# A change to a kernel

A Trainium2 kernel in raw Bass. Each change is traced through the code before it is run; then its result is given, and at the end why.

## The inputs

From the reference program:

~~~python
D_MODEL = 1024
BATCH = 1
SEQ = 256
DEPTH = 2
HEAD_DIM = 64
MOBA_HEADS = 8
SWA_HEADS = 8
SWA_KV_HEADS = 2
MOBA_WIDTH = MOBA_HEADS * HEAD_DIM
SWA_WIDTH = SWA_HEADS * HEAD_DIM
SWA_KV_WIDTH = SWA_KV_HEADS * HEAD_DIM
MIX_WIDTH = MOBA_WIDTH + SWA_WIDTH
IN_WIDTH = 3 * MOBA_WIDTH + SWA_WIDTH + 2 * SWA_KV_WIDTH
MOBA_BLOCK = 256
MOBA_TOPK = 3
MOBA_Q_CHUNK = 32
SWA_WINDOW = 128
D_FF = -(-8 * D_MODEL // (3 * 256)) * 256
ROPE_THETA = 10000.0
EPS = 1e-6
NEG_INF = -1e30
SPLIT_OFFSETS = [MOBA_WIDTH, 2 * MOBA_WIDTH, 3 * MOBA_WIDTH,
                 3 * MOBA_WIDTH + SWA_WIDTH, 3 * MOBA_WIDTH + SWA_WIDTH + SWA_KV_WIDTH]
kernel_name = "hymba_moba_swa_sink_sandwich_trunk"
_drawn_inputs = setup_inputs
def setup_inputs(seed: int = 0) -> dict:
    key = jax.random.key(seed)
    ks = jax.random.split(key, 16)
    f32 = jnp.float32
    def nrm(k, shape, scale):
        return jax.random.normal(k, shape, f32) * scale
    def gain(k, width):
        return 1.0 + 0.05 * jax.random.normal(k, (DEPTH, width), f32)
    return {
        "x": jax.random.normal(ks[0], (BATCH, SEQ, D_MODEL), f32),
        "w_in": nrm(ks[1], (DEPTH, D_MODEL, IN_WIDTH), D_MODEL ** -0.5),
        "b_in": nrm(ks[2], (DEPTH, IN_WIDTH), 0.02),
        "w_out": nrm(ks[3], (DEPTH, MIX_WIDTH, D_MODEL), MIX_WIDTH ** -0.5),
        "g_attn_pre": gain(ks[4], D_MODEL),
        "g_attn_post": gain(ks[5], D_MODEL),
        "g_moba_out": gain(ks[6], MOBA_WIDTH),
        "g_swa_out": gain(ks[7], SWA_WIDTH),
        "attn_sinks": nrm(ks[8], (DEPTH, SWA_HEADS), 0.5),
        "g_ffn_pre": gain(ks[9], D_MODEL),
        "g_ffn_post": gain(ks[10], D_MODEL),
        "w_gate": nrm(ks[11], (DEPTH, D_MODEL, D_FF), D_MODEL ** -0.5),
        "w_up": nrm(ks[12], (DEPTH, D_MODEL, D_FF), D_MODEL ** -0.5),
        "w_down": nrm(ks[13], (DEPTH, D_FF, D_MODEL), D_FF ** -0.5),
    }
def setup_inputs(seed=0):
    import zlib
    import numpy as np
    out = dict(_drawn_inputs(seed))
    spreads = {}
    factors = {'attn_sinks': 3.348}
    for name, (base, spread) in spreads.items():
        noise = np.random.default_rng([zlib.crc32(name.encode()), seed]).standard_normal(out[name].shape)
        drawn = base * np.exp(spread * noise) if base else spread * noise
        out[name] = __import__('jax').numpy.asarray(drawn.astype(out[name].dtype))
    for name, factor in factors.items():
        out[name] = (out[name] * factor).astype(out[name].dtype)
    return out
~~~

## The kernel

This version passes the check below. Parts that the changes do not touch are left out, as marked.

~~~python
from contextlib import ExitStack
import concourse.bass as bass
from concourse import mybir
F32 = mybir.dt.float32
F32R = mybir.dt.float32r
BF16 = mybir.dt.bfloat16
ACT = mybir.ActivationFunctionType
ALU = mybir.AluOpType
AX = mybir.AxisListType
P = 128
D = 1024
T = 2
SEQ = P * T
HEAD = 64
# ... lines 15 to 19 left out
BANK = 512
# ... lines 21 to 23 left out
MOBA, SWA = 0, 1
# ... lines 25 to 37 left out
KF_OWN = 20
# ... lines 39 to 41 left out
EARLY = {0: ((0, 2), (2, 4), (4, 8)), 1: ((0, 2), (2, 4))}
# ... lines 43 to 47 left out
def before(b, slots=SLOTS):
# ... lines 49 to 68 left out
        self.at = {n: i for i, n in enumerate(self.names)}
# ... lines 70 to 76 left out
    def done(self, L, name):
        return L * self.n + self.at[name] + 1
HOLDS = [[] for _ in range(8)]
# ... lines 80 to 98 left out
HOLDS[6] += [("ht", 0, 0, 0), ("qk", 0, 0), ("qk", 1, 0), ("qk", 0, 1), ("qk", 1, 1), ("qk", 2, 0), ("qk", 2, 1),
             ("qk", 3, 0), ("qk", 3, 1), ("mix", SWA, 0), ("mix", SWA, 1), ("mix", MOBA, 0), ("mix", MOBA, 1),
             ("ht", 1, 0, 0)]
HOLDS[7] += [("ht", 0, 1, 0), ("pv", SWA, 0), ("pv", SWA, 1), ("pv", MOBA, 0), ("pv", MOBA, 1), ("ht", 1, 1, 0)]
BANK_OF = {name: b for b in range(8) for name in HOLDS[b]}
def trunk(nc, x_in, b_in, g_attn_pre, g_attn_post, g_moba, g_swa, sinks_in,
          g_ffn_pre, g_ffn_post, w_blocks, cos_in, sin_in, xT_first_in, xT_second_in, out):
    depth = b_in.shape[0]
    with ExitStack() as ctx:
        def sb(name, shape, dt=F32):
            return ctx.enter_context(nc.sbuf_tensor(name, shape, dt))
        def sem(name):
            return ctx.enter_context(nc.semaphore(name))
        x = sb("x", [P, T, D])
        actT = {s: sb("actT_" + s, [P, D // P, SEQ], F32R) for s in "hl"}
        fT = {s: sb("fT_" + s, [P, KF_OWN, SEQ], F32R) for s in "hl"}
        raw = sb("raw", [P, RAW, BLOCK])
        w = {s: sb("w_" + s, [P, SLOTS, BLOCK], F32R) for s in "hl"}
# ... lines 117 to 120 left out
        work = sb("work", [P, 11, BANK])
        stage = work[:, 0, :]
        roped = {(ci, t): work[:, 1 + (T * ci + t - T) % 3, :] for ci in range(1, 4) for t in range(T)}
        probs = work[:, 4:6, :]
        probsT = work[:, 6:8, :]
        o = [work[:, 8 + t, :] for t in range(T)]
        roped.update({(0, t): o[t][:, 0:KV] for t in range(T)})
        rope_tmp = work[:, 10, :]
        y = [work[:, 0:2, :], work[:, 4:6, :]]
        work_row = work[:].rearrange("p a n -> p (a n)")
        xT_row = [work_row[:, 4 * BANK - D // P:4 * BANK + D], work_row[:, 4 * BANK + D:4 * BANK + 2 * D]]
        xT = [work_row[:, 4 * BANK + t * D:4 * BANK + (t + 1) * D].rearrange("p (k n) -> p k n", n=P) for t in range(T)]
        gT = work_row[:, 4 * BANK - D // P:4 * BANK]
        still = work[:, 9, :].bitcast(BF16)
        silu = [work[:, 6 + t, :] for t in range(T)]
        f = [work[:, 8 + t, :] for t in range(T)]
        squares = [work[:, 2 + t, :] for t in range(T)]
        crossed = [work[:, 4 + t, :] for t in range(T)]
# ... lines 139 to 143 left out
        cos = sb("cos", [P, T, HEAD // 2])
        sin = sb("sin", [P, T, HEAD // 2])
# ... lines 146 to 156 left out
        junk = [[silu[t].bitcast(BF16) for t in range(T)], [rope_tmp.bitcast(BF16)] * T]
        bank = [ctx.enter_context(nc.psum_tensor(f"bank{b}", [P, BANK], F32)) for b in range(8)]
        x_in_done = [sem(f"x_in_done{t}") for t in range(T)]
        xT_in_done = [sem(f"xT_in_done{t}") for t in range(T)]
        still_ready = sem("still_ready")
        part_in = {(b, p): sem(f"part_in{b}_{p}") for b in EARLY for p in range(len(EARLY[b]) - 1)}
# ... lines 163 to 179 left out
        full = [sem(f"full{b}") for b in range(8)]
# ... lines 181 to 184 left out
        squares_x = sem("squares_x")
# ... lines 186 to 203 left out
        dve_step = sem("dve_step")
        HELD = [Order(names) for names in HOLDS]
        RAW_IN = [Order([b for b in range(NB) if slot(b, RAW) == n]) for n in range(RAW)]
        USED = Order([b for b in range(NB) if not completes(b, T - 1)])
        tiles = [(ph, t) for ph in range(2) for t in range(T)]
        X_READY, ROWS, SQ_X, R_X, R_Y = (Order(tiles) for _ in range(5))
        SQ_Y = Order([(ph, t, c) for ph, t in tiles for c in range(2)])
# ... lines 211 to 219 stand in the diff
        SINK_ARG, SINK_EXP = Order([0, 1]), Order([0, 1])
        HIT = Order([("ht", 0, 0, 0), ("ht", 0, 0, 1), ("ht", 0, 1, 0), ("ht", 0, 1, 1), ("mix", SWA, 0),
                     ("mix", SWA, 1), ("mix", MOBA, 0), ("mix", MOBA, 1), ("ht", 1, 0, 0), ("ht", 1, 0, 1),
                     ("ht", 1, 1, 0), ("ht", 1, 1, 1)])
        F_PARTS = Order([(c, t) for c in range(FFN_CHUNKS) for t in range(T)])
        def transposed(name):
            if name[0] == "ht":
                return actT, 4 * name[3], 4, name[2]
            if name[0] == "mix":
# ... lines 229 to 241 left out
        def early_cols(b, p):
            n = BLOCKS[b][4]
            return slice(EARLY[b][p][0] * n, EARLY[b][p][1] * n)
        def tokens(t):
            return slice(t * P, (t + 1) * P)
# ... lines 247 to 250 left out
        def _(sp):
            def place_free(sem, count):
                sp.wait_ge(sem, count)
                sp.sem_inc(places_free, 1)
            def load_block(L, b, wait=True):
                r = slot(b, RAW)
                if wait:
                    place_free(lo_ready, L * NB + before(b, RAW) + 1)
                sp.dma_start(raw[:, r, :], w_blocks[L, b]).then_inc(raw_in[r], 16)
            def load_bias(L, ci):
                col, n = PROJ_COLS[ci]
                sp.dma_start(bias[:, ci % 2, 0:n], broadcast(b_in[L, col:col + n], n)).then_inc(bias_in[ci % 2], 16)
            def load_sinks(L):
                sp.dma_start(sinks[:].rearrange("p j i -> p (j i)"), broadcast(sinks_in[L], HEADS)
                             ).then_inc(sinks_loaded, 16)
            def projected(L, ci, t):
                name = ("proj", ci, t)
                place_free(drained[BANK_OF[name]], HELD[BANK_OF[name]].done(L, name) + 1)
            def load_part(b, p):
# ... lines 270 to 285 stand in the diff
                for b in range(RAW + 1, NB):
                    load_block(L, b)
                    if b == 6:
                        place_free(rows_ready, ROWS.done(L, (0, 1)))
                        sp.dma_start(gain_a[:, 0:GROUP], broadcast(g_moba[L], GROUP)).then_inc(gain_a_in, 16)
                        sp.dma_start(gain_a[:, GROUP:D], broadcast(g_swa[L], GROUP)).then_inc(gain_a_in, 16)
                        sp.dma_start(gain_b[:], broadcast(g_attn_post[L], D)).then_inc(gain_b_in, 16)
# ... lines 293 to 301 left out
                    if b == 15:
                        projected(L, 4, 1)
                        sp.dma_start(gain_ffn, broadcast(g_ffn_pre[L], D)).then_inc(gain_ffn_in, 16)
                    if b == 24:
                        place_free(x_ready, X_READY.done(L, (0, 1)))
                        sp.dma_start(gain_b[:], broadcast(g_ffn_post[L], D)).then_inc(gain_b_in, 16)
                if L < depth - 1:
                    following = L + 1
                    place_free(rows_ready, ROWS.done(L, (1, 1)))
                    sp.dma_start(gain_a[:], broadcast(g_attn_pre[following], D)).then_inc(gain_a_in, 16)
# ... lines 312 to 314 left out
                    for b in range(RAW + 1):
                        load_block(following, b)
            sp.wait_ge(x_ready, X_READY.done(depth - 1, (1, 0)))
            sp.dma_start(out[0, tokens(0), :], x[:, 0, :]).then_inc(out_done, 16)
            for c in range(2):
                sp.wait_ge(half_ready, c + 1)
                cols = slice(c * BANK, (c + 1) * BANK)
                sp.dma_start(out[0, tokens(1), cols], x[:, 1, cols]).then_inc(out_done, 16)
            sp.wait_ge(out_done, 16 * 3)
        @block.gpsimd
        def _(pool):
# ... lines 326 to 328 left out
            for t in range(T):
                for half in range(2):
                    b = BANK_OF["ht", 0, t, half]
                    HELD[b].tick(("ht", 0, t, half))
                    pool.sem_inc(full[b], 1)
# ... lines 334 to 352 left out
            def link(L, ins):
                n_step[0] += 1
                ins.then_inc(pool_step, 1)
                pool.wait_ge(pool_step, n_step[0])
            def rms_x(L, ph, t):
                pool.wait_ge(squares_x, SQ_X.done(L, (ph, t)))
                nc.gpsimd.tensor_tensor(ss_x[:, t:t + 1], ss_x[:, t:t + 1], eps, ALU.add).then_inc(eps_added, 1)
                pool.wait_ge(eps_added, R_X.done(L, (ph, t)))
                nc.gpsimd.tensor_tensor(rstd_x[:, t:t + 1], ss_x[:, t:t + 1], minus_half, ALU.pow
                                        ).then_inc(rstd_x_ready, 1)
                R_X.tick((ph, t))
            def rms_y(L, ph, t):
                pool.wait_ge(squares_y, SQ_Y.done(L, (ph, t, 0)))
                link(L, nc.gpsimd.tensor_tensor(ss_y[:, t, 0:1], ss_y[:, t, 0:1], eps, ALU.add))
                pool.wait_ge(squares_y, SQ_Y.done(L, (ph, t, 1)))
# ... lines 368 to 370 left out
                R_Y.tick((ph, t))
            def rms_o(L, g, t):
                b = BANK_OF["pv", g, t]
                pool.wait_ge(drained[b], HELD[b].done(L, ("pv", g, t)) + 1)
# ... lines 375 to 378 left out
            def exchange(L, c, t):
# ... lines 380 to 383 left out
                for i in range(4):
                    for j in range(4):
                        ins = nc.gpsimd.tensor_copy(crossed[t][32 * j:32 * j + 32, i * n:(i + 1) * n],
                                                    squares[t][32 * i:32 * i + 32, j * n:(j + 1) * n])
                ins.then_inc(crossed_in[t], 1)
# ... lines 389 to 411 left out
        def _(act):
            def hi(L, b, wait=True):
                r = slot(b, RAW)
                act.wait_ge(raw_in[r], RAW_IN[r].done(L, b) * 16)
                last = before(b)
                if last < 0 and completes(last % NB, T - 1):
                    pass
                elif completes(last % NB, T - 1):
                    name = completes(last, T - 1)[-1]
                    act.wait_ge(full[BANK_OF[name]], HELD[BANK_OF[name]].done(L, name))
                elif wait:
                    act.wait_ge(block_used, USED.done(L, last % NB) + (USED.n if last >= 0 else 0))
                nc.scalar.activation(w["h"][:, slot(b), :], raw[:, r, :], ACT.Copy).then_inc(hi_ready, 1)
            def hi_early(b, p):
                cols = early_cols(b, p)
                act.wait_ge(part_in.get((b, p), raw_in[b]), 16)
                nc.scalar.activation(w["h"][:, b, cols], raw[:, b, cols], ACT.Copy
                                     ).then_inc(hi_part.get((b, p), hi_ready), 1)
            def hiT_early(t, half):
                if half == 0:
                    act.wait_ge(xT_in_done[t], 16)
                for k in range(4 * half, 4 * half + 4):
                    nc.scalar.activation(actT["h"][:, k, tokens(t)], xT[t][:, k, :], ACT.Copy, scale=gT[:, k:k + 1]
                                         ).then_inc(hiT_first[t], 1)
            def after(L, b):
                for c in freed_by(b):
                    hi(L, c)
            def hiT(L, name):
                b = BANK_OF[name]
                dst, k, nk, t = transposed(name)
                act.wait_ge(full[b], HELD[b].done(L, name))
                nc.scalar.activation(dst["h"][:, k:k + nk, tokens(t)],
                                     bank[b][:, 0:nk * P].rearrange("p (k n) -> p k n", k=nk), ACT.Copy
                                     ).then_inc(hiT_ready, 1)
                HIT.tick(name)
            def hi_f(L, c, t):
                act.wait_ge(crossed_in[t], f_count(L, c))
                nc.scalar.activation(f_part("h", c, t), f_view(c, t), ACT.Copy).then_inc(f_hi_ready, 1)
                F_PARTS.tick((c, t))
            def sum_x(L, ph, t):
                into = junk[ph][t] if (L, ph) != (0, 0) else work[:, t, :].bitcast(BF16)
                nc.scalar.activation(into, x[:, t, :], ACT.Square, scale=D ** -0.5,
                                     accum_out=ss_x[:, t:t + 1]).then_inc(squares_x, 1)
                SQ_X.tick((ph, t))
            def sum_y(L, ph, t, halves=(0, 1)):
                for c in halves:
                    name = ("down" if ph else "out", t, c)
                    b = BANK_OF[name]
                    act.wait_ge(full[b], HELD[b].done(L, name))
                    nc.scalar.activation(y[t][:, c, :], bank[b][:], ACT.Square, scale=D ** -0.5,
                                         accum_out=ss_y[:, t, c:c + 1]).then_inc(squares_y, 1)
                    SQ_Y.tick((ph, t, c))
            def keep_qk(L, ci, t):
                b = BANK_OF["qk", ci, t]
                act.wait_ge(full[b], HELD[b].done(L, ("qk", ci, t)))
                dst = (kT[SWA], qT[SWA], kT[MOBA], qT[MOBA])[ci]
                n = dst.shape[1]
                nc.scalar.activation(dst[:, :, tokens(t)], bank[b][:, 0:n * P].rearrange("p (i n) -> p i n", i=n),
                                     ACT.Copy).then_inc(drained[b], 1)
            def exps(L, g, r):
# ... lines 472 to 474 left out
                for j in range(2):
                    if (g, r) != (SWA, 0):
                        pg, pr = rounds[rounds.index((g, r)) - 1]
                        act.wait_ge(full[4 + j], HELD[4 + j].done(L, ("pt", pg, pr, j)))
                    for n, i in enumerate(pairs):
                        last = nc.scalar.activation(probs[:, j, n * keys:(n + 1) * keys],
                                                    bank[4 + j][:, n * keys:(n + 1) * keys], ACT.Exp,
# ... lines 482 to 484 left out
            def keep_probsT(L, g, r):
                for j in range(2):
                    act.wait_ge(full[4 + j], HELD[4 + j].done(L, ("pt", g, r, j)))
                    if (g, r) != (SWA, 0):
                        pg, pr = rounds[rounds.index((g, r)) - 1]
                        if j == 0 or pr == 1:
                            act.wait_ge(probsT_used, PV.done(L, (pg, pr, j)))
                        else:
                            act.wait_ge(full[7], HELD[7].done(L, ("pv", pg, ROUNDS[pr][0])))
                    nc.scalar.activation(probsT[:, j, :], bank[4 + j][:], ACT.Copy).then_inc(drained[4 + j], 1)
# ... lines 495 to 498 left out
            def sum_o(L, g, t):
                b = BANK_OF["pv", g, t]
                act.wait_ge(o_ready, O_READY.done(L, (g, t)))
                nc.scalar.activation(bank[b][:], o[t], ACT.Square, scale=GROUP ** -0.5, accum_out=ss_o[:, t:t + 1]
                                     ).then_inc(drained[b], 1)
            def silus(L, c, t):
                n = min(BANK, FF - c * BANK)
                b = BANK_OF["gate", c, t]
                act.wait_ge(full[b], HELD[b].done(L, ("gate", c, t)))
                if c == 0:
                    act.wait_ge(rstd_x_ready, R_X.done(L, (1, t)))
                else:
                    bu = BANK_OF["up", c - 1, t]
# ... lines 512 to 534 stand in the diff
                    keep_qk(L, 0, 0)
                    keep_qk(L, 1, 0)
                    after(L, 1)
                    after(L, 2)
                else:
                    hiT(L, ("ht", 0, 1, 0))
                    hiT(L, ("ht", 0, 1, 1))
                    keep_qk(L, 0, 0)
                    keep_qk(L, 1, 0)
                    after(L, 0)
                    after(L, 1)
                    after(L, 2)
                exps(L, SWA, 0)
                sink_exps(L, 0)
                keep_qk(L, 0, 1)
# ... lines 550 to 557 stand in the diff
                exps(L, SWA, 2)
                sink_exps(L, 1)
# ... lines 560 to 567 stand in the diff
                hiT(L, ("mix", SWA, 0))
                keep_probsT(L, MOBA, 0)
                after(L, 7)
                exps(L, MOBA, 1)
                hiT(L, ("mix", SWA, 1))
# ... lines 573 to 575 left out
                hiT(L, ("mix", MOBA, 0))
# ... lines 577 to 581 left out
                hiT(L, ("mix", MOBA, 1))
# ... lines 583 to 620 left out
                if L < depth - 1:
                    hi(L + 1, 0)
# ... lines 623 to 626 left out
                    hi(L + 1, 1)
                    hi(L + 1, 2)
                sum_y(L, 1, 1)
                if L < depth - 1:
                    hi(L + 1, 3)
# ... lines 632 to 634 left out
        def _(dve):
            PER_LAYER = 20
            n_step = [0]
            def link(L, ins):
                n_step[0] += 1
                ins.then_inc(dve_step, 1)
# ... lines 641 to 645 left out
            def after(L, b):
                for c in freed_by(b):
                    lo(L, c)
            def lo_early(b, p):
                cols = early_cols(b, p)
                if (b, p) in hi_part:
                    dve.wait_ge(hi_part[b, p], 1)
                else:
                    dve.wait_ge(hi_ready, b + 1)
                nc.vector.tensor_tensor(w["l"][:, b, cols], raw[:, b, cols], w["h"][:, b, cols].bitcast(F32),
                                        ALU.subtract).then_inc(lo_part.get((b, p), lo_ready), 1)
# ... lines 657 to 662 left out
            def loT(L, name):
                b = BANK_OF[name]
                dst, k, nk, t = transposed(name)
                dve.wait_ge(hiT_ready, HIT.done(L, name))
                nc.vector.tensor_tensor(dst["l"][:, k:k + nk, tokens(t)],
                                        bank[b][:, 0:nk * P].rearrange("p (k n) -> p k n", k=nk),
                                        dst["h"][:, k:k + nk, tokens(t)].bitcast(F32), ALU.subtract
                                        ).then_inc(drained[b], 1)
            def scale_rows(L, ph, t):
                if ph == 0:
# ... lines 673 to 675 left out
                gain = gain_ffn if ph else gain_a[:]
# ... lines 677 to 679 left out
            def project(L, ci, t):
                b = BANK_OF["proj", ci, t]
                n = PROJ_COLS[ci][1]
                if t == 0:
                    dve.wait_ge(bias_in[ci % 2], (L * (3 - ci % 2) + ci // 2 + 1) * 16)
                if ci == 0:
                    dve.wait_ge(rstd_x_ready, R_X.done(L, (0, t)))
                dve.wait_ge(full[b], HELD[b].done(L, ("proj", ci, t)))
                dst = v[MOBA][:, t, :] if ci == 4 else stage
                if ci < 4 and (L, ci, t) != (0, 0, 0):
                    dve.wait_ge(rotated, turned(L, (ci, t)) - 1)
                if ci == 0:
                    n = KV
                    nc.vector.scalar_tensor_tensor(v[SWA][:, t, :], bank[b][:, KV:2 * KV], rstd_x[:, t:t + 1],
                                                   bias[:, 0, KV:2 * KV], ALU.mult, ALU.add)
                nc.vector.scalar_tensor_tensor(dst[:, 0:n], bank[b][:, 0:n], rstd_x[:, t:t + 1],
                                               bias[:, ci % 2, 0:n], ALU.mult, ALU.add).then_inc(drained[b], 1)
                if ci < 4:
                    rotate(L, ci, t, n)
            def rotate(L, ci, t, n):
# ... lines 700 to 704 left out
                if (ci, t) in ((2, 1), (3, 0), (3, 1)):
                    past = {(2, 1): (1, 0), (3, 0): (1, 1), (3, 1): (2, 0)}[ci, t]
                    held = BANK_OF[("qk", *past)]
                    dve.wait_ge(full[held], HELD[held].done(L, ("qk", *past)))
                dve.wait_ge(drained[b], HELD[b].done(L, ("proj", ci, t)) + 1)
# ... lines 710 to 716 left out
                straight, crossed = (m[:, 0:n].rearrange("p (j i d) -> p j i d", j=2, d=HEAD) for m in (stage, rope_tmp))
                dst = roped[ci, t][:, 0:n].rearrange("p (i j d) -> p j i d", j=2, d=HEAD)
                nc.vector.tensor_tensor(dst[:, :, :, 0:half], straight[:, :, :, 0:half], crossed[:, :, :, half:HEAD],
                                        ALU.subtract)
                nc.vector.tensor_tensor(dst[:, :, :, half:HEAD], straight[:, :, :, half:HEAD], crossed[:, :, :, 0:half],
                                        ALU.add).then_inc(rotated, 1)
            def maxima(L, g, r):
                t, pairs = ROUNDS[r]
                n = len(pairs)
                i = slice(pairs[0], pairs[0] + n)
# ... lines 727 to 734 left out
                for j in range(2):
                    dve.wait_ge(full[4 + j], HELD[4 + j].done(L, ("scores", g, r, j)))
                    for q, head in enumerate(pairs):
                        own = bank[4 + j][:, q * keys:(q + 1) * keys]
                        ins = nc.vector.tensor_tensor_reduce(
                            own, own, mask, SCALE, sinks[:, j, head:head + 1] if g == SWA else NEG,
                            ALU.add, ALU.max, top[:, j, head:head + 1])
                link(L, ins)
# ... lines 743 to 750 left out
            def normalise(L, g, t):
                b = BANK_OF["pv", g, t]
                sums = row_sum[:, g, t, :, :].rearrange("p j i -> p (j i)")
                dve.wait_ge(full[b], HELD[b].done(L, ("pv", g, t)))
# ... lines 755 to 758 left out
                nc.vector.tensor_tensor(o[t].rearrange("p (h d) -> p h d", h=HEADS),
                                        bank[b][:].rearrange("p (h d) -> p h d", h=HEADS),
                                        sums.unsqueeze(2).broadcast_to([P, HEADS, HEAD]), ALU.mult
# ... lines 762 to 770 left out
            def scale_y(L, ph, t):
                for c in range(2):
                    name = ("down" if ph else "out", t, c)
                    b = BANK_OF[name]
                    if (t, c) == (0, 0):
                        dve.wait_ge(gain_b_in, (L * 2 + ph + 1) * 16)
                    dve.wait_ge(squares_y, SQ_Y.done(L, (ph, t, c)))
                    nc.vector.tensor_tensor(y[t][:, c, :], bank[b][:], gain_b[:, c * BANK:(c + 1) * BANK], ALU.mult
                                            ).then_inc(drained[b], 1)
            def update_x(L, ph, t):
                b = BANK_OF["down" if ph else "out", t, 1]
                dve.wait_ge(drained[b], HELD[b].done(L, ("down" if ph else "out", t, 1)) + 1)
                dve.wait_ge(rstd_y_ready, R_Y.done(L, (ph, t)))
                nc.vector.scalar_tensor_tensor(x[:, t, :], y[t].rearrange("p a n -> p (a n)"), rstd_y[:, t:t + 1],
                                               x[:, t, :], ALU.mult, ALU.add).then_inc(x_ready, 1)
                X_READY.tick((ph, t))
            def finish_x():
                name = ("down", 1, 1)
                b = BANK_OF[name]
                dve.wait_ge(drained[b], HELD[b].done(depth - 1, name) + 1)
                dve.wait_ge(rstd_y_ready, R_Y.done(depth - 1, (1, 1)))
                for c in range(2):
                    cols = slice(c * BANK, (c + 1) * BANK)
                    nc.vector.scalar_tensor_tensor(x[:, 1, cols], y[1][:, c, :], rstd_y[:, 1:2], x[:, 1, cols],
                                                   ALU.mult, ALU.add).then_inc(half_ready, 1)
            def swiglu(L, c, t):
                n = min(BANK, FF - c * BANK)
                b = BANK_OF["up", c, t]
                dve.wait_ge(full[b], HELD[b].done(L, ("up", c, t)))
                bg = BANK_OF["gate", c, t]
                dve.wait_ge(drained[bg], HELD[bg].done(L, ("gate", c, t)) + 1)
                if c:
                    dve.wait_ge(squares_ready[t], f_count(L, c - 1))
                nc.vector.scalar_tensor_tensor(f[t][:, 0:n], bank[b][:, 0:n], rstd_x[:, t:t + 1], silu[t][:, 0:n],
                                               ALU.mult, ALU.mult).then_inc(drained[b], 1)
            def squares_f(L, c, t):
                b = BANK_OF["up", c, t]
                n = P * f_blocks(c)
                dve.wait_ge(drained[b], HELD[b].done(L, ("up", c, t)) + 1)
# ... lines 810 to 816 left out
                nc.vector.tensor_tensor(f_part("l", c, t), f_view(c, t), f_part("h", c, t).bitcast(F32), ALU.subtract
                                        ).then_inc(f_lo_ready, 1)
            nc.vector.memset(still, 0.0).then_inc(still_ready, 1)
            dve.wait_ge(xT_in_done[0], 16)
            loT_early(0, 0)
# ... lines 822 to 830 stand in the diff
            lo(0, 2)
# ... lines 832 to 840 stand in the diff
                    after(L, 1)
                    after(L, 2)
                    normalise(L, SWA, 0)
                    maxima(L, SWA, 1)
                    project(L, 2, 0)
                else:
                    project(L, 0, 0)
# ... lines 848 to 850 left out
                    project(L, 1, 0)
                    project(L, 0, 1)
# ... lines 853 to 855 left out
                    project(L, 1, 1)
                    project(L, 2, 0)
# ... lines 858 to 860 left out
                project(L, 2, 1)
                if L:
                    after(L, 3)
                project(L, 3, 0)
# ... lines 865 to 869 left out
                project(L, 3, 1)
# ... lines 871 to 873 left out
                project(L, 4, 0)
                scale_o(L, SWA, 1)
                loT(L, ("mix", SWA, 0))
# ... lines 877 to 880 left out
                project(L, 4, 1)
                loT(L, ("mix", SWA, 1))
                scale_o(L, MOBA, 0)
                after(L, 8)
                loT(L, ("mix", MOBA, 0))
# ... lines 886 to 890 left out
                loT(L, ("mix", MOBA, 1))
# ... lines 892 to 956 left out
        def _(pe):
            def claim(L, name):
                b = BANK_OF[name]
                HELD[b].tick(name)
                pe.wait_ge(drained[b], HELD[b].before(L, name) + 1)
                return bank[b]
            def landed(L, name):
                b = BANK_OF[name]
                pe.wait_ge(drained[b], HELD[b].done(L, name) + 1)
            def multiply(L, t, b, halves=(0, 1)):
                m, k0, nk, col, n = BLOCKS[b]
                first = k0 == (4 if m == "out" else 0)
                final = completes(b, t)
                if m == "in":
                    names = [("proj", (b + 1) // 2, t)]
                elif m == "down":
                    names = [("down", t, c) for c in range(2)]
                elif m == "out":
                    names = [("out", t, col // BANK)]
                else:
                    names = [(m, col // BANK, t)]
                if halves[0] == 0:
                    if t == 0:
                        pe.wait_ge(lo_ready, L * NB + b + 1)
                    if first:
                        for name in names:
                            claim(L, name)
                left, at = (fT, k0) if m == "down" else (actT, k0)
                if m == "down" and k0 >= KF_OWN:
                    left, at = actT, k0 - KF_OWN
                n = min(n, BANK)
                right = {s: w[s][:, slot(b), :].rearrange("p (k n) -> p k n", k=nk) for s in "hl"}
                steps = [(k, s, r, name) for k in range(halves[0] * nk // 2, (halves[-1] + 1) * nk // 2)
                         for s, r in (("h", "h"), ("h", "l"), ("l", "h")) for name in names]
                if final:
                    steps.sort(key=lambda step: names.index(step[3]))
                for k, s, r, name in steps:
                    c = name[2] if m == "down" else 0
                    ins = nc.tensor.matmul(bank[BANK_OF[name]][:, 0:n], left[s][:, at + k, tokens(t)],
                                           right[r][:, k, c * BANK:c * BANK + n],
                                           start=first and k == 0 and (s, r) == ("h", "h"),
                                           stop=name in final and k == nk - 1 and (s, r) == ("l", "h"))
                    if name in final and k == nk - 1 and (s, r) == ("l", "h"):
                        ins.then_inc(full[BANK_OF[name]], 1)
                if t == T - 1 and halves[-1] == 1 and not final:
                    ins.then_inc(block_used, 1)
                    USED.tick(b)
            def early(b, t, p, *products, last=False):
                name = ("proj", b, t)
                nk, n = BLOCKS[b][2], BLOCKS[b][4]
                right = {s: w[s][:, b, :].rearrange("p (k n) -> p k n", k=nk) for s in "hl"}
                for s, r in products:
                    if (b, p) in hi_part:
                        pe.wait_ge((lo_part if r == "l" else hi_part)[b, p], 1)
                    else:
                        pe.wait_ge(lo_ready if r == "l" else hi_ready, b + 1)
                    for k in range(*EARLY[b][p]):
                        first = k == 0 and (s, r) == ("h", "h")
                        if first:
                            claim(0, name)
                        pe.wait_ge((loT_first if s == "l" else hiT_first)[t], k + 1)
                        ins = nc.tensor.matmul(bank[BANK_OF[name]][:, 0:n], actT[s][:, k, tokens(t)], right[r][:, k, :],
                                               start=first,
                                               stop=last and (s, r) == products[-1] and k == nk - 1)
                return ins
            def warm(n):
                pe.wait_ge(still_ready, 1)
                for _ in range(n):
                    nc.tensor.matmul(bank[5][:], still[:, 0:P], still[:, P:P + BANK], start=True, stop=True)
            def transpose(L, name, src, n):
                out_ = claim(L, name)
                for q in range(n):
                    ins = nc.tensor.transpose(out_[:, q * P:(q + 1) * P], src(q), ident[:])
                ins.then_inc(full[BANK_OF[name]], 1)
            def rows(L, ph, t):
                pe.wait_ge(rows_ready, ROWS.done(L, (ph, t)))
                for half in range(2):
                    transpose(L, ("ht", ph, t, half), lambda q: y[t][:, half, q * P:(q + 1) * P], 4)
            def qk(L, ci, t):
                pe.wait_ge(rotated, turned(L, (ci, t)))
                transpose(L, ("qk", ci, t), lambda q: roped[ci, t][:, q * P:(q + 1) * P], 1 if ci == 0 else 4)
            def scores(L, g, r):
                t, pairs = ROUNDS[r]
                keys = P * (t + 1)
                last_q, last_k = (("qk", 1, t), ("qk", 0, t)) if g == SWA else (("qk", 3, t), ("qk", 2, t))
                for name in (last_q, last_k):
                    landed(L, name)
                for j in range(2):
                    claim(L, ("scores", g, r, j))
                for n, i in enumerate(pairs):
                    for j in range(2):
                        side = slice(j * HEAD, (j + 1) * HEAD)
                        last = n == len(pairs) - 1
                        ins = nc.tensor.matmul(bank[4 + j][:, n * keys:(n + 1) * keys], qT[g][side, i, tokens(t)],
                                               kT[g][side, i if g == MOBA else 0, 0:keys], start=n == 0, stop=last)
                        if last:
                            ins.then_inc(full[4 + j], 1)
            def probs_transposed(L, g, r, j):
                pe.wait_ge(drained[4 + j], HELD[4 + j].done(L, ("scores", g, r, j)) + 1)
                transpose(L, ("pt", g, r, j), lambda q: probs[:, j, q * P:(q + 1) * P], 4)
            def values(L, g, r, j):
                t, pairs = ROUNDS[r]
                if r < 2 and j == 0:
                    claim(L, ("pv", g, t))
                landed(L, ("pt", g, r, j))
                b = BANK_OF["pv", g, t]
                blocks = t + 1
                if j == 0:
                    ci = 0 if g == SWA else 4
                    landed(L, ("proj", ci, t))
                for n, i in enumerate(pairs):
                    h = 4 * j + i
# ... lines 1069 to 1076 stand in the diff
                    ins.then_inc(probsT_used, 1)
                    PV.tick((g, r, j))
            def mix(L, g, t):
                pe.wait_ge(o_scaled, O_SCALED.done(L, (g, t)))
                transpose(L, ("mix", g, t), lambda q: o[t][:, q * P:(q + 1) * P], 4)
            def f_landed(L, c):
                pe.wait_ge(f_lo_ready, F_PARTS.done(L, (c, T - 1)))
            def rows_landed(L, ph, t):
                for half in range(2):
                    landed(L, ("ht", ph, t, half))
            hh, hl, lh = ("h", "h"), ("h", "l"), ("l", "h")
# ... lines 1088 to 1097 stand in the diff
            early(1, 1, 0, hh, lh)
            early(1, 0, 0, hl)
            early(1, 1, 0, hl)
            early(1, 0, 1, hh, lh)
            early(1, 1, 1, hh, lh)
            early(1, 0, 1, hl)
            early(1, 1, 1, hl).then_inc(block_used, 1)
            USED.tick(1)
            pe.wait_ge(const_ready, 8)
            for L in range(depth):
                if L == 0:
                    multiply(L, 0, 2)
# ... lines 1110 to 1135 stand in the diff
                    multiply(L, 0, 1)
                    multiply(L, 0, 2)
                    rows(L, 0, 1)
                    qk(L, 0, 0)
                    multiply(L, 0, 3)
                    rows_landed(L, 0, 1)
                    multiply(L, 1, 0)
                    qk(L, 1, 0)
                    multiply(L, 1, 1)
                    multiply(L, 1, 2)
# ... lines 1146 to 1167 stand in the diff
                multiply(L, 1, 5)
                qk(L, 2, 1)
                multiply(L, 1, 6, (0,))
                probs_transposed(L, SWA, 2, 0)
                probs_transposed(L, SWA, 2, 1)
                multiply(L, 1, 6, (1,))
                values(L, SWA, 2, 0)
                values(L, SWA, 2, 1)
                multiply(L, 0, 7)
                qk(L, 3, 0)
                multiply(L, 0, 8, (0,))
                scores(L, MOBA, 0)
                qk(L, 3, 1)
                multiply(L, 0, 8, (1,))
                multiply(L, 1, 7, (0,))
                mix(L, SWA, 0)
# ... lines 1184 to 1192 stand in the diff
                multiply(L, 0, 9, (0,))
# ... lines 1194 to 1206 stand in the diff
                probs_transposed(L, MOBA, 2, 1)
                multiply(L, 0, 12, (0,))
# ... lines 1209 to 1216 stand in the diff
                landed(L, ("mix", MOBA, 1))
                multiply(L, 1, 11, (0,))
                rows(L, 1, 0)
                multiply(L, 1, 11, (1,))
                multiply(L, 1, 12)
# ... lines 1222 to 1226 left out
                rows(L, 1, 1)
# ... lines 1228 to 1245 left out
                for b in range(NB - 4, NB):
                    if b == NB - 2:
                        if L < depth - 1:
                            rows(L + 1, 0, 0)
                    multiply(L, 1, b)
def kernel(**inputs):
# ... lines 1252 to 1264 left out
    steps = np.arange(0, HEAD, 2, dtype=np.float32) / np.float32(HEAD)
# ... lines 1266 to 1279 left out
~~~

## The check

Each version is built for the chip and then run in the instruction-level simulator with its race detector on. The run must end, and the outputs must be finite and agree with the reference within bounds. A version can fail by a data race, a semaphore race, a deadlock, NaN or inf, wrong values, a read of memory that it has not written, or a refusal by the build. The simulator fills memory that was never written with NaN and refuses most reads of bytes that still belong to an earlier tile.

## Change 1, to the kernel above

~~~diff
--- before.py
+++ after.py
@@ -211,9 +211,9 @@
         groups = [(SWA, 0), (SWA, 1), (MOBA, 0), (MOBA, 1)]
         O_READY, R_O, O_SCALED = (Order(groups) for _ in range(3))
         later = [(1, 1), (2, 0), (2, 1), (3, 0), (3, 1)]
-        turns = [[(0, 0), (0, 1), (1, 0)] + later, [(0, 0), (1, 0), (0, 1)] + later]
+        turns = [(0, 0), (1, 0), (0, 1)] + later
         def turned(L, key):
-            return len(turns[0]) * L + turns[min(L, 1)].index(key) + 1
+            return len(turns) * L + turns.index(key) + 1
         rounds = [(g, r) for g in (SWA, MOBA) for r in range(3)]
         MAX = Order(rounds)
         PV = Order([(g, r, j) for g, r in rounds for j in range(2) if r == 1 or j == 0])
@@ -270,16 +270,19 @@
                 cols = early_cols(b, p)
                 sp.dma_start(raw[:, b, cols], w_blocks[0, b, :, cols]).then_inc(part_in.get((b, p), raw_in[b]), 16)
             sp.dma_start(xT_row[0], xT_first_in).then_inc(xT_in_done[0], 16)
-            for b in EARLY:
-                for p in range(len(EARLY[b])):
-                    load_part(b, p)
+            load_part(0, 0)
+            load_part(0, 1)
+            sp.dma_start(xT_row[1], xT_second_in).then_inc(xT_in_done[1], 16)
+            load_part(0, 2)
+            load_part(1, 0)
+            load_part(1, 1)
             load_block(0, 2, wait=False)
             load_bias(0, 0)
             sp.dma_start(cos[:], cos_in.rearrange("(t p) n -> p t n", p=P)).then_inc(tables_in, 16)
             sp.dma_start(sin[:], sin_in.rearrange("(t p) n -> p t n", p=P)).then_inc(tables_in, 16)
             sp.dma_start(x[:, 0, :], x_in[0, 0:P, :]).then_inc(x_in_done[0], 16)
+            load_block(0, 3)
             sp.dma_start(x[:, 1, :], x_in[0, P:SEQ, :]).then_inc(x_in_done[1], 16)
-            load_block(0, 3)
             load_sinks(0)
             load_bias(0, 1)
             for L in range(depth):
@@ -512,23 +515,21 @@
                     act.wait_ge(drained[bu], HELD[bu].done(L, ("up", c - 1, t)) + 1)
                 nc.scalar.activation(silu[t][:, 0:n], bank[b][:, 0:n], ACT.Silu, scale=rstd_x[:, t:t + 1]
                                      ).then_inc(drained[b], 1)
-            act.wait_ge(xT_in_done[0], 16)
-            nc.scalar.dma_start(xT_row[1], xT_second_in).then_inc(xT_in_done[1], 16)
             hiT_early(0, 0)
             hi_early(0, 0)
             hi_early(0, 1)
             hiT_early(0, 1)
+            hiT_early(1, 0)
             hi_early(0, 2)
-            hiT_early(1, 0)
             hiT_early(1, 1)
             hi_early(1, 0)
             hi_early(1, 1)
             hi(0, 2, wait=False)
             act.wait_ge(x_in_done[0], 16)
             sum_x(0, 0, 0)
+            hi(0, 3)
             act.wait_ge(x_in_done[1], 16)
             sum_x(0, 0, 1)
-            hi(0, 3)
             for L in range(depth):
                 if L == 0:
                     after(L, 0)
@@ -550,8 +551,11 @@
                 keep_probsT(L, SWA, 0)
                 after(L, 3)
                 keep_qk(L, 1, 1)
-                after(L, 4)
+                if L:
+                    after(L, 4)
                 exps(L, SWA, 1)
+                if L == 0:
+                    after(L, 4)
                 sum_o(L, SWA, 0)
                 keep_probsT(L, SWA, 1)
                 keep_qk(L, 2, 0)
@@ -560,8 +564,8 @@
                 keep_qk(L, 2, 1)
                 keep_probsT(L, SWA, 2)
                 after(L, 5)
+                keep_qk(L, 3, 0)
                 after(L, 6)
-                keep_qk(L, 3, 0)
                 sum_o(L, SWA, 1)
                 keep_qk(L, 3, 1)
                 exps(L, MOBA, 0)
@@ -822,9 +826,9 @@
             lo_early(0, 0)
             lo_early(0, 1)
             loT_early(0, 1)
-            lo_early(0, 2)
             dve.wait_ge(xT_in_done[1], 16)
             loT_early(1, 0)
+            lo_early(0, 2)
             loT_early(1, 1)
             lo_early(1, 0)
             lo_early(1, 1)
@@ -832,9 +836,9 @@
             for L in range(depth):
                 if L == 0:
                     project(L, 0, 0)
-                    project(L, 0, 1)
                     lo(L, 3)
                     project(L, 1, 0)
+                    project(L, 0, 1)
                     after(L, 0)
                     maxima(L, SWA, 0)
                     project(L, 1, 1)
@@ -1069,8 +1073,11 @@
                     cols = slice(h * HEAD, (h + 1) * HEAD) if g == MOBA else slice(j * HEAD, (j + 1) * HEAD)
                     for kb in range(blocks):
                         at = (n * blocks + kb) * P
-                        ins = nc.tensor.matmul(bank[b][:, h * HEAD:(h + 1) * HEAD], probsT[:, j, at:at + P],
-                                               v[g][:, kb, cols], start=kb == 0, stop=kb == blocks - 1)
+                        for side in range(2):
+                            rows = slice(side * HEAD, (side + 1) * HEAD)
+                            ins = nc.tensor.matmul(bank[b][rows, h * HEAD:(h + 1) * HEAD],
+                                                   probsT[:, j, at + side * HEAD:at + (side + 1) * HEAD],
+                                                   v[g][:, kb, cols], start=kb == 0, stop=kb == blocks - 1)
                 if j == 1 and r != 1:
                     ins.then_inc(full[b], 1)
                 else:
@@ -1088,10 +1095,10 @@
             warm(16)
             early(0, 0, 0, hh, lh, hl)
             early(0, 0, 1, hh, lh, hl)
+            early(0, 1, 0, hh, lh, hl)
+            early(0, 1, 1, hh, lh, hl)
             early(0, 0, 2, hh, lh)
             early(0, 0, 2, hl, last=True).then_inc(full[BANK_OF["proj", 0, 0]], 1)
-            early(0, 1, 0, hh, hl, lh)
-            early(0, 1, 1, hh, hl, lh)
             early(0, 1, 2, hh, hl)
             early(0, 1, 2, lh, last=True).then_inc(full[BANK_OF["proj", 0, 1]], 1)
             early(1, 0, 0, hh, lh)
@@ -1110,26 +1117,11 @@
                     multiply(L, 1, 2)
                     multiply(L, 0, 3)
                     qk(L, 0, 0)
+                    multiply(L, 1, 3, (0,))
                     qk(L, 1, 0)
-                    multiply(L, 1, 3, (0,))
+                    multiply(L, 1, 3, (1,))
                     scores(L, SWA, 0)
                     qk(L, 0, 1)
-                    multiply(L, 1, 3, (1,))
-                    multiply(L, 0, 4)
-                    probs_transposed(L, SWA, 0, 0)
-                    probs_transposed(L, SWA, 0, 1)
-                    multiply(L, 1, 4, (0,))
-                    values(L, SWA, 0, 0)
-                    values(L, SWA, 0, 1)
-                    qk(L, 1, 1)
-                    multiply(L, 1, 4, (1,))
-                    scores(L, SWA, 1)
-                    multiply(L, 0, 5)
-                    multiply(L, 0, 6, (0,))
-                    probs_transposed(L, SWA, 1, 0)
-                    probs_transposed(L, SWA, 1, 1)
-                    multiply(L, 0, 6, (1,))
-                    qk(L, 2, 0)
                 else:
                     rows_landed(L, 0, 0)
                     multiply(L, 0, 0)
@@ -1146,22 +1138,21 @@
                     scores(L, SWA, 0)
                     multiply(L, 1, 3)
                     qk(L, 0, 1)
-                    multiply(L, 0, 4, (0,))
-                    probs_transposed(L, SWA, 0, 0)
-                    multiply(L, 0, 4, (1,))
-                    probs_transposed(L, SWA, 0, 1)
-                    multiply(L, 1, 4, (0,))
-                    values(L, SWA, 0, 0)
-                    values(L, SWA, 0, 1)
-                    qk(L, 1, 1)
-                    multiply(L, 1, 4, (1,))
-                    scores(L, SWA, 1)
-                    multiply(L, 0, 5)
-                    multiply(L, 0, 6, (0,))
-                    probs_transposed(L, SWA, 1, 0)
-                    probs_transposed(L, SWA, 1, 1)
-                    qk(L, 2, 0)
-                    multiply(L, 0, 6, (1,))
+                multiply(L, 0, 4)
+                probs_transposed(L, SWA, 0, 0)
+                multiply(L, 1, 4, (0,))
+                probs_transposed(L, SWA, 0, 1)
+                qk(L, 1, 1)
+                values(L, SWA, 0, 0)
+                values(L, SWA, 0, 1)
+                multiply(L, 1, 4, (1,))
+                scores(L, SWA, 1)
+                multiply(L, 0, 5)
+                multiply(L, 0, 6, (0,))
+                probs_transposed(L, SWA, 1, 0)
+                multiply(L, 0, 6, (1,))
+                probs_transposed(L, SWA, 1, 1)
+                qk(L, 2, 0)
                 values(L, SWA, 1, 0)
                 values(L, SWA, 1, 1)
                 scores(L, SWA, 2)
@@ -1184,9 +1175,8 @@
                 multiply(L, 1, 7, (1,))
                 probs_transposed(L, MOBA, 0, 0)
                 probs_transposed(L, MOBA, 0, 1)
-                multiply(L, 1, 8, (0,))
+                multiply(L, 1, 8)
                 values(L, MOBA, 0, 0)
-                multiply(L, 1, 8, (1,))
                 values(L, MOBA, 0, 1)
                 scores(L, MOBA, 1)
                 landed(L, ("mix", SWA, 0))
@@ -1194,13 +1184,15 @@
                 mix(L, SWA, 1)
                 multiply(L, 0, 9, (1,))
                 probs_transposed(L, MOBA, 1, 0)
+                multiply(L, 0, 10, (0,))
                 probs_transposed(L, MOBA, 1, 1)
-                multiply(L, 0, 10, (0,))
+                multiply(L, 0, 10, (1,))
                 values(L, MOBA, 1, 0)
                 values(L, MOBA, 1, 1)
                 mix(L, MOBA, 0)
                 scores(L, MOBA, 2)
-                multiply(L, 0, 10, (1,))
+                landed(L, ("mix", SWA, 1))
+                multiply(L, 1, 9, (0,))
                 landed(L, ("mix", MOBA, 0))
                 multiply(L, 0, 11)
                 probs_transposed(L, MOBA, 2, 0)
@@ -1209,8 +1201,7 @@
                 values(L, MOBA, 2, 0)
                 values(L, MOBA, 2, 1)
                 multiply(L, 0, 12, (1,))
-                landed(L, ("mix", SWA, 1))
-                multiply(L, 1, 9)
+                multiply(L, 1, 9, (1,))
                 multiply(L, 1, 10, (0,))
                 mix(L, MOBA, 1)
                 multiply(L, 1, 10, (1,))
~~~

### Trace

1. Hunks in the diff's order.
 - `turns`: one list for both layers; `rotated` counts.
 - SP prologue: `xT_row[1]` load moved here from ACT; parts reordered; `load_block(0, 3)` before the load of `x[:, 1, :]`.
 - ACT prologue: `hiT_early(1, 0)` before `hi_early(0, 2)`; `hi(0, 3)` before `sum_x(0, 0, 1)`.
 - ACT loop: `after(L, 4)` behind `exps(SWA, 1)` in layer 0; `keep_qk(L, 3, 0)` before `after(L, 6)`.
 - DVE prologue: `loT_early(1, 0)` before `lo_early(0, 2)`.
 - DVE loop, layer 0: `lo(L, 3)`, `project(1, 0)`, then `project(0, 1)`.
 - `values`: each matmul split into two 64-row outputs.
 - PE prologue: early products reordered.
 - PE loop: common SWA section; half blocks, `qk(1, 1)` and `values` moved; block 9 for t=1 split.

2. `turns`. Layer 0 indices are now (0,0)=1, (1,0)=2, (0,1)=3, (1,1)=4. DVE issues exactly that order in layer 0. `project` waits `turned - 1`: 1 for (1,0), 2 for (0,1), 3 for (1,1). PE runs qk(0,0), qk(1,0), qk(0,1), waiting for 1, 2, 3. Layer 1 starts at 8 + 1 = 9, as before. The counts agree.

3. SP prologue. Could the two xT loads overlap? `xT_row[0]` covers words 2040 to 3071 of `work_row`, `xT_row[1]` covers 3072 to 4095. They are disjoint, and each has its own semaphore reaching 16. The dropped ACT wait on `xT_in_done[0]` is repeated inside `hiT_early(0, 0)`. Block 3 still passes `place_free(lo_ready, ...)` before its raw slot is overwritten. No cycle appears: its condition is met by early `lo` work that does not need `x[:, 1, :]`.

4. Early stage. `hiT_early(1, 0)` waits for `xT_in_done[1]`, issued by SP without a consumer wait. DVE's `loT_early(1, 0)` needs the ACT results issued earlier. PE's `early(0, 1, ...)` needs `hiT_first[1]` counts and earlier block parts; it precedes `early(0, 0, 2)`, which needs `hi_early(0, 2)` and `lo_early(0, 2)`. Neither of these waits for PE. Interleaving proj(0,0) and proj(0,1) needs distinct banks; the proj part of `HOLDS` is left out, so it stays open.

5. ACT prologue, in memory terms. `sum_x` with (L, ph) = (0, 0) has `into = ... work[:, t, :].bitcast(BF16)`. For t=0 it writes `work[:, 0, :]`, which is `stage`. For t=1 it writes all 1024 bf16 of `work[:, 1, :]`, 2048 bytes per partition. Who else owns row 1? `roped[ci, t]` is row `1 + (T * ci + t - T) % 3`; for (1,0) that is 1 + 0 = 1. So `rotate(0, 1, 0, n)` on DVE writes the bytes that `sum_x(0, 0, 1)` on ACT writes.

6. Is that pair ordered by the old DVE order? There, `project(0, 1)` came before `project(1, 0)` and waited `rstd_x_ready, R_X.done(0, (0, 1))` = 2. That count follows Pool's `rms_x`, which waits `squares_x` for t=1, incremented by `sum_x(0, 0, 1)`. The write to row 1 was therefore closed. Additionally `lo(L, 3)` waited for `hi(0, 3)`, which ACT issued after `sum_x(0, 0, 1)`.

7. New DVE order: `project(0, 0)` waits for `rstd_x_ready` 1 only, covering t=0. `lo(L, 3)` waits for block 3's `hi`, now issued before `sum_x(0, 0, 1)`, so its completion says nothing about that activation. `project(1, 0)` skips the rstd wait because `if ci == 0` is false. Its remaining waits are `bias_in[1]` at 16, `full` of proj(1,0), and `rotated` 1.

8. Does one of those carry the ordering? `bias_in[1]` comes from SP, whose `load_bias(0, 1)` is issued after the `x[:, 1, :]` load but waits neither for it nor for ACT. The Trainium skill's DMA page also says separate DMAs are not ordered by sharing a queue. `full` of proj(1,0) comes after `multiply(0, 0, 2)`, which needs `lo_ready` 3, i.e. block 2; ACT's `hi(0, 2)` precedes both sums. `rotate` then waits for the drain of proj(1,0), DVE's own increment. Lines 700 to 704 and 710 to 716 are left out; no printed wait there concerns `squares_x` or R_X, and the diff does not touch them. PE's `const_ready` of 8 has its increments left out, though it gated this product before too.

9. Concretely: ACT finishes `hi(0, 3)`, and its `sum_x(0, 0, 1)` may run late. DVE may do `lo(0, 3)`, project (1,0) and write row 1. Concretely: ACT then writes squares over row 1, before PE's `qk(0, 1, 0)` reads `roped[1, 0]`. With printed waits only, ACT's write is unordered with the DVE write. Even if timing puts ACT first, no semaphore expresses it.

10. `values`. `rows` is assigned only inside `values`, so the outer function stays intact. Outputs start at partitions 0 and 64; stationary width is 64, moving width 64. By the Trainium skill's PSUM page, a starting matmul clears bits in the bank for the quadrants it writes: 0-1 for side 0, 2-3 for side 1. For kb=0 then 1, side 1's start leaves side 0's bits alone, and previous heads are complete. Accumulation holds. Increments stay on the last matmul, which the TensorE page says completes last.

11. Remaining reorderings. `qk(1, 1)` before `values` follows bank 6's listed order after (0,1), and ACT drains (0,1) earlier. `exps(SWA, 1)` before `after(4)` needs `maxima(SWA, 1)`, printed ahead of later weight work in layer 0. `keep_qk(3, 0)` needs `multiply(0, 7)`, not the blocks freed by 6. Block 9's first half waits for mix SWA 1 first; its claim of out(1,0) depends on unprinted bank lists.

12. Weighing: the moved `project(1, 0)` and moved `hi(0, 3)` together strip both orderings over `work[:, 1, :]`. This lies in layer 0's start, ahead of the open bank question in step 11. The forecast is an unordered ACT/DVE access reported by the race detector.

Verdict before the run: it fails with a data race (chance of passing: 8 in 100).

### Result

The version failed with a data race.

~~~text
RaceCondition: Single-core race (core 0)
WRITE(work) without proper synchronization with prior op WRITE(work) which is Activation instruction #25, but this WRITE is only synchronized with Activation instructions through #24.
Prior Instruction I-1017 : ACT Activation wait:S[x_in_done1]>=16 out=[dt.bfloat16@work_set+1024:[[11264, 128], [1, 1024]], dt.float32@norms_set+1:[[16, 128], [1, 1]]] in=[dt.float32@x_set+1024:[[2048, 128], [1, 1024]], 0, 0.03125, 0] func=ActivationFunctionType.Square  update:S[squares_x]++1
Current Instruction I-1776 : DVE TensorTensor wait:S[dve_step]>=2 out=[dt.float32@work_set+512:[[5632, 128], [64, 2], [128, 4], [1, 32]]] in=[dt.float32@work_set:[[5632, 128], [64, 8], [1, 32]], dt.float32@work_set+5152:[[5632, 128], [64, 8], [1, 32]]] op=AluOpType.subtract 
~~~

## Trying a fix

Steps 5 to 9 found this. Activation #25, I-1017, waiting on `x_in_done1`, is `sum_x(0, 0, 1)`, writing `work` words 512 to 1023; DVE's I-1776 is the first rotation half of `(1, 0)`, writing at 512. Row 2 separates them: its next user there, `(1, 1)`, follows `project(0, 1)`.

~~~diff
--- before.py
+++ after.py
@@ -453,5 +453,5 @@
                 F_PARTS.tick((c, t))
             def sum_x(L, ph, t):
-                into = junk[ph][t] if (L, ph) != (0, 0) else work[:, t, :].bitcast(BF16)
+                into = junk[ph][t] if (L, ph) != (0, 0) else work[:, 2 * t, :].bitcast(BF16)
                 nc.scalar.activation(into, x[:, t, :], ACT.Square, scale=D ** -0.5,
                                      accum_out=ss_x[:, t:t + 1]).then_inc(squares_x, 1)
~~~

The squares for t=1 now cover words 1024 to 1535, clear of `gT` at 2040 and of both `xT` rows. The first printed later write there is `rotate(0, 1, 1)`, behind the `rstd_x_ready` wait of 2 in `project(0, 1)`. No count changes. The remaining risk is a left-out user of row 2, or a second fault in the reordered PE banks or the split `values`; neither is likely enough to expect failure. Chance of passing: 79 in 100.

The patched version passed the check.

The run confirms that `2 * t` leaves no conflict the detector finds; the version was not run on a chip. The patch cures the fault: it separates the two writes and adds no wait, so the new order and its overlap stay. That no left-out line uses row 2 in that span was a guess, consistent with the pass. No other printed place needs mending: `project(0, 0)` waits for the first sum before `stage` is written.

## Why change 1 failed

The deciding rule is that two accesses of the same bytes by different engines, at least one of them a write, need an order made by waits, directly or through other engines, even where one result is junk. The Trainium skill's architecture page calls unsynchronised access by independent engines a real hazard. Before the change, `project(L, 0, 1)` stood ahead of `project(L, 1, 0)` and its `rstd_x_ready` wait covered the second sum. The wait of `lo(L, 3)` covered it too, because ACT issued `hi(0, 3)` after that sum; the change took away both. On a chip, a late `sum_x(0, 0, 1)` could put squares over roped queries (not run).

The trace in hindsight. The forecast was right, by the true cause. Steps 5 to 7 decided it, and they hold. The message confirms that DVE's last covered ACT instruction was the one before the second sum.

The result settles step 8's doubt about the left-out lines of `rotate`: none orders the pair. Step 6 on `lo` waiting for `hi` rested on a left-out body, which the message supports. Steps 4 and 11 left bank order open; the patched version keeps those lines and passed, so the check found no fault there. Step 11 on the blocks freed by 6 was a guess. Step 1 was wrong that the SP prologue reorders the parts: they keep their order, and only the load of `xT_row[1]` goes in between them. No second fault showed.

To carry over. When a reordering moves a consumer ahead of the one whose wait happened to cover a scratch write, list every writer and reader of that scratch row and find which semaphore count still orders each conflicting pair. Junk outputs of an accumulate-only activation count as writers.
